# A change to a kernel

A Trainium2 kernel in raw Bass for eight cores. Each change is traced through the code before it is run; then its result is given, and at the end why.

## The reference

~~~python
import math
import jax, jax.numpy as jnp
from jax import lax
import numpy as np
D_MODEL = 1024
BATCH = 4
SEQ = 4096
DEPTH = 1
D_MIX = D_MODEL
W_A = D_MIX // 2
W_B = D_MIX - W_A
CHUNK = 128
HEADS_A = 8
DH_A = W_A // HEADS_A
SPATIAL_INIT_STD = 0.02
S5_GROUP = 16
S5_GROUPS = W_B // S5_GROUP
S5_STATE = 64
DT_MIN = 1e-3
DT_MAX = 1e-1
N_EXPERT_GROUPS = 4
EXPERTS_PER_GROUP = 8
TOP_K = 2
D_EXPERT = 256
PLE_DIM = 256
EPS = 1e-6
kernel_name = "hymba_gmlp_s5_hmoe_block"
def rmsnorm(x, g):
    xf = x.astype(jnp.float32)
    y = xf * lax.rsqrt(jnp.mean(xf * xf, axis=-1, keepdims=True) + EPS)
    return (y * g.astype(jnp.float32)).astype(x.dtype)
def gmlp_mixer(u, v, sgu_gain, w_s, b_s):
    bsz, seq, _ = u.shape
    u = jax.nn.gelu(u)
    v = rmsnorm(jax.nn.gelu(v), sgu_gain)
    v = v.reshape(bsz, seq // CHUNK, CHUNK, HEADS_A, DH_A)
    mask = jnp.tril(jnp.ones((CHUNK, CHUNK), dtype=v.dtype))
    z = jnp.einsum('hts,bcshd->bcthd', w_s * mask, v) + b_s.T[None, None, :, :, None]
    return u * z.reshape(bsz, seq, W_A)
def s5_mixer(s, a_re, a_im, log_dt, b_re, b_im, c_re, c_im, d_skip, w_glu, b_glu):
    dtype = s.dtype
    f32 = jnp.float32
    bsz, seq, _ = s.shape
    sf = s.astype(f32)
    lam = lax.complex(a_re.astype(f32), a_im.astype(f32))
    dt = jnp.exp(log_dt.astype(f32))[:, None]
    a_bar = jnp.exp(lam * dt)
    b_mat = lax.complex(b_re.astype(f32), b_im.astype(f32))
    b_bar = ((a_bar - 1.0) / lam)[..., None] * b_mat
    ug = sf.reshape(bsz, seq, S5_GROUPS, S5_GROUP).astype(jnp.complex64)
    bu = jnp.einsum('gpc,bsgc->bsgp', b_bar, ug)
    a_seq = jnp.broadcast_to(a_bar, bu.shape)
    def combine(left, right):
        a_l, b_l = left
        a_r, b_r = right
        return a_r * a_l, a_r * b_l + b_r
    _, states = lax.associative_scan(combine, (a_seq, bu), axis=1)
    c_mat = lax.complex(c_re.astype(f32), c_im.astype(f32))
    y = jnp.einsum('gcp,bsgp->bsgc', c_mat, states).real.reshape(bsz, seq, W_B)
    y = jax.nn.gelu(y + d_skip.astype(f32) * sf)
    gl = y @ w_glu.astype(f32) + b_glu.astype(f32)
    out = gl[..., :W_B] * jax.nn.sigmoid(gl[..., W_B:])
    return out.astype(dtype)
def hier_moe(xn, w_coarse, b_coarse, w_fine, b_fine, w_gate_e, w_up_e, w_down_e):
    bsz, seq, d = xn.shape
    n = bsz * seq
    xt = xn.reshape(n, d)
    xf = xt.astype(jnp.float32)
    pc = jax.nn.softmax(xf @ w_coarse.astype(jnp.float32) + b_coarse.astype(jnp.float32), axis=-1)
    g_sel = jnp.argmax(pc, axis=-1)
    p_g = jnp.max(pc, axis=-1)
    lf_all = jnp.einsum('nd,gde->nge', xf, w_fine.astype(jnp.float32)) + b_fine.astype(jnp.float32)
    lf = jnp.take_along_axis(lf_all, g_sel[:, None, None], axis=1)[:, 0]
    pf = jax.nn.softmax(lf, axis=-1)
    top_v, top_i = lax.top_k(pf, TOP_K)
    top_w = top_v / jnp.sum(top_v, axis=-1, keepdims=True) * p_g[:, None]
    comb_e = jnp.sum(jax.nn.one_hot(top_i, EXPERTS_PER_GROUP, dtype=jnp.float32) * top_w[..., None], axis=1)
    comb = (jax.nn.one_hot(g_sel, N_EXPERT_GROUPS, dtype=jnp.float32)[:, :, None] * comb_e[:, None, :]).astype(xt.dtype)
    y = jnp.zeros((n, d), dtype=xt.dtype)
    for g in range(N_EXPERT_GROUPS):
        h = jax.nn.silu(jnp.einsum('nd,edf->nef', xt, w_gate_e[g])) * jnp.einsum('nd,edf->nef', xt, w_up_e[g])
        y = y + jnp.einsum('nef,efd->nd', h * comb[:, g, :, None], w_down_e[g])
    return y.reshape(bsz, seq, d)
def setup_inputs(seed: int = 0) -> dict:
    key = jax.random.key(seed)
    ks = iter(jax.random.split(key, 40))
    L, D = DEPTH, D_MODEL
    G, P, C = S5_GROUPS, S5_STATE, S5_GROUP
    NG, EPG, F = N_EXPERT_GROUPS, EXPERTS_PER_GROUP, D_EXPERT
    nrm = lambda shape, std: jax.random.normal(next(ks), shape, jnp.float32) * std
    gain = lambda shape: 1.0 + nrm(shape, 0.02)
    n_idx = jnp.arange(P, dtype=jnp.float32)
    return {
        "x": nrm((BATCH, SEQ, D), 1.0),
        "p": nrm((L, BATCH, SEQ, PLE_DIM), 1.0),
        "norm1": gain((L, D)),
        "w_in": nrm((L, D, 2 * W_A + W_B), D ** -0.5),
        "sgu_norm": gain((L, W_A)),
        "w_spatial": nrm((L, HEADS_A, CHUNK, CHUNK), SPATIAL_INIT_STD),
        "b_spatial": gain((L, HEADS_A, CHUNK)),
        "a_re": -0.5 + nrm((L, G, P), 0.01),
        "a_im": math.pi * n_idx[None, None, :] + nrm((L, G, P), 0.01),
        "log_dt": jax.random.uniform(next(ks), (L, G), jnp.float32, math.log(DT_MIN), math.log(DT_MAX)),
        "b_re": nrm((L, G, P, C), (2 * C) ** -0.5),
        "b_im": nrm((L, G, P, C), (2 * C) ** -0.5),
        "c_re": nrm((L, G, C, P), (2 * P) ** -0.5),
        "c_im": nrm((L, G, C, P), (2 * P) ** -0.5),
        "d_skip": nrm((L, W_B), 1.0),
        "w_glu": nrm((L, W_B, 2 * W_B), W_B ** -0.5),
        "b_glu": nrm((L, 2 * W_B), 0.02),
        "out_norm_a": gain((L, W_A)),
        "out_norm_b": gain((L, W_B)),
        "w_out": nrm((L, D_MIX, D), D_MIX ** -0.5),
        "norm2": gain((L, D)),
        "w_coarse": nrm((L, D, NG), D ** -0.5),
        "b_coarse": nrm((L, NG), 0.01),
        "w_fine": nrm((L, NG, D, EPG), D ** -0.5),
        "b_fine": nrm((L, NG, EPG), 0.01),
        "w_gate_e": nrm((L, NG, EPG, D, F), D ** -0.5),
        "w_up_e": nrm((L, NG, EPG, D, F), D ** -0.5),
        "w_down_e": nrm((L, NG, EPG, F, D), F ** -0.5),
        "norm3": gain((L, D)),
        "w_ple_gate": nrm((L, D, D), D ** -0.5),
        "w_ple_proj": nrm((L, PLE_DIM, D), PLE_DIM ** -0.5),
        "final_norm": gain((D,)),
    }
def reference(x, p, norm1, w_in, sgu_norm, w_spatial, b_spatial, a_re, a_im, log_dt,
              b_re, b_im, c_re, c_im, d_skip, w_glu, b_glu, out_norm_a, out_norm_b,
              w_out, norm2, w_coarse, b_coarse, w_fine, b_fine, w_gate_e, w_up_e,
              w_down_e, norm3, w_ple_gate, w_ple_proj, final_norm):
    h = x
    for i in range(DEPTH):
        hn = rmsnorm(h, norm1[i])
        proj = hn @ w_in[i]
        u = proj[..., :W_A]
        v = proj[..., W_A:2 * W_A]
        s = proj[..., 2 * W_A:]
        o_a = gmlp_mixer(u, v, sgu_norm[i], w_spatial[i], b_spatial[i])
        o_b = s5_mixer(s, a_re[i], a_im[i], log_dt[i], b_re[i], b_im[i], c_re[i], c_im[i],
                       d_skip[i], w_glu[i], b_glu[i])
        mix = jnp.concatenate([rmsnorm(o_a, out_norm_a[i]), rmsnorm(o_b, out_norm_b[i])], axis=-1)
        h = h + mix @ w_out[i]
        h = h + hier_moe(rmsnorm(h, norm2[i]), w_coarse[i], b_coarse[i], w_fine[i], b_fine[i],
                         w_gate_e[i], w_up_e[i], w_down_e[i])
        gate = jax.nn.sigmoid(rmsnorm(h, norm3[i]) @ w_ple_gate[i])
        h = h + gate * (p[i] @ w_ple_proj[i])
    return rmsnorm(h, final_norm)
~~~

## The kernel

This version passes the check below. Parts that the changes do not touch are left out, as marked.

~~~python
import math
import numpy as np
import ml_dtypes
from contextlib import ExitStack
import concourse.bass as bass
import concourse.mybir as mybir
from concourse.bass_utils import run_bass_kernel_spmd
F32 = mybir.dt.float32
BF16 = mybir.dt.bfloat16
I32 = mybir.dt.int32
AF = mybir.ActivationFunctionType
ALU = mybir.AluOpType
SAME_ENG_WAIT = True
N_DMA_SEMS = 124
DMA_CLS = {"hw": (0, 12), "sw": (12, 8), "w0": (20, 8), "wl": (28, 8), "gat": (36, 4), "sct": (40, 4), "out": (44, 8), "xgat": (52, 2), "xsct": (54, 2), "xwl": (56, 2)}
for _e in range(32):
    DMA_CLS[f"xg{_e}"] = (60 + 2 * _e, 1)
    DMA_CLS[f"xs{_e}"] = (61 + 2 * _e, 1)
NO_HALO = False
NE = 32
NB = 10
NBB = 7
NCOL = 152
NTAIL = 24
BASE = 16512
TOP = 229344
WSZ = 128 * 6144
EPS = 1e-6
NTOK = 2048
GELU = AF.Gelu_apprx_tanh
def _is_psum_key(k):
    if isinstance(k, tuple):
        k = k[0]
    return isinstance(k, str) and k.startswith("ps")
# ... lines 35 to 37 left out
    def __init__(self, ap, keys):
        self.ap = ap
        self.keys = tuple(keys) if isinstance(keys, (list, tuple)) else (keys,)
    def __getitem__(self, idx):
        return V(self.ap[idx], self.keys)
    def rk(self, *keys):
        return V(self.ap, keys)
    def re(self, pattern, **kw):
        return V(self.ap.rearrange(pattern, **kw), self.keys)
    def bc(self, shape):
        return V(self.ap.broadcast_to(list(shape)), self.keys)
    def us(self, d):
        return V(self.ap.unsqueeze(d), self.keys)
class Mem:
    def __init__(self, lo, hi):
        self.cur = lo
        self.hi = hi
    def take(self, shape, dtype):
        n = 4 if dtype in (F32, I32) else 2
        for d in shape[1:]:
            n *= d
        off = self.cur
        self.cur = off + (n + 31) // 32 * 32
        assert self.cur <= self.hi, (shape, self.cur, self.hi)
        return off
class Prog:
# ... lines 64 to 66 left out
        self.es = ExitStack()
# ... lines 68 to 76 left out
        self.last = {}
        self.dmas_since_barrier = []
    def tile(self, shape, dtype, key=None, es=None):
        self.uid += 1
        name = f"t{self.uid}"
        t = self.nc.alloc_sbuf_tensor_at(name, list(shape), dtype, offset=(es or self.mem).take(shape, dtype))
        return V(t[:], key or name)
    def ptile(self, shape, dtype, key=None, es=None):
        self.uid += 1
        name = f"p{self.uid}"
        t = (es or self.es).enter_context(self.nc.psum_tensor(name, list(shape), dtype))
        return V(t[:], key or name)
    def _s(self, k):
        s = self.st.get(k)
        if s is None:
            s = self.st[k] = {"w": [], "r": [], "war": [], "pw": [], "pr": [], "blk": None}
        if self.blk != s["blk"]:
            if self.blk is not None:
                s["pw"] = list(set(s["pw"] + s["w"]))
                s["pr"] = list(set(s["pr"] + s["r"] + s["war"]))
            s["blk"] = self.blk
        return s
    def add(self, eng, fn, reads=(), writes=(), pwrites=(), is_dma=False, extra_deps=(), cls=None):
        op = Op()
        op.eng = eng
        op.fn = fn
        op.signal = False
        op.seq = 0
        op.is_dma = is_dma
        op.idx = len(self.ops)
        op.blk = self.blk
        deps = set(extra_deps)
        for k in reads:
            s = self._s(k)
            deps.update(s["w"])
            deps.update(s["pw"])
            if _is_psum_key(k):
                for r_ in s["r"] + s["pr"]:
                    if self.ops[r_].eng != eng:
                        deps.add(r_)
            s["r"].append(op.idx)
        for k in writes:
            s = self._s(k)
            for part in ("r", "w", "war", "pr", "pw"):
                deps.update(s[part])
            s["w"] = [op.idx]
            s["r"] = []
            s["war"] = []
            if self.blk is None:
                s["pr"] = []
                s["pw"] = []
        for k in pwrites:
            s = self._s(k)
            if s["r"] or (self.blk is None and s["pr"]):
                s["war"] = list(set(s["r"] + s["w"]))
                s["r"] = []
                s["w"] = []
                if self.blk is None:
                    s["war"] = list(set(s["war"] + s["pr"] + s["pw"]))
                    s["pr"] = []
                    s["pw"] = []
            deps.update(s["pr"])
            deps.update(s["pw"])
            deps.update(s["war"])
            s["w"].append(op.idx)
        deps.discard(op.idx)
        if is_dma:
            cls = cls or ("sw" if eng == "pool" else "hw")
            base, cnt = DMA_CLS[cls]
            k = self.cls_n.get(cls, 0)
            self.cls_n[cls] = k + 1
            op.slot = base + k % cnt
            self.dma_uses[op.slot] += 1
            op.target = 16 * self.dma_uses[op.slot]
            if cls != "w0":
                self.dmas_since_barrier.append(op.idx)
        elif fn is not None:
            self.last[eng] = op.idx
        op.deps = deps
        self.ops.append(op)
        return op
    def barrier(self):
        deps = set(self.last.values()) | set(self.dmas_since_barrier)
        self.dmas_since_barrier = []
        for e in ("pe", "act", "dve", "pool", "sp"):
            self.add(e, None, extra_deps=deps)
        self.st = {k: v for k, v in self.st.items() if k in self.keep}
    def emit(self, final_wait_keys=()):
# ... lines 165 to 167 left out
        def skip_same(dop, op):
            return dop.eng == op.eng and (not op.is_dma) and (dop.eng == "pe" or not SAME_ENG_WAIT)
# ... lines 170 to 181 left out
        sems = {e: self.es.enter_context(nc.semaphore(f"sem_{e}")) for e in engs}
        dsem = [self.es.enter_context(nc.semaphore(f"dsem{i}")) for i in range(N_DMA_SEMS)]
        streams = {e: [op for op in ops if op.eng == e] for e in engs}
        def run(eng_name, eng):
            waited = {}
            def one(op):
# ... lines 188 to 205 left out
                for key, val in need.items():
                    if waited.get(key, 0) >= val:
                        continue
                    waited[key] = val
# ... lines 210 to 222 left out
            def note(op):
                nonlocal done_seq
                if op.is_dma:
                    done_dma[op.slot] = op.target
                elif op.signal:
                    done_seq = op.seq
# ... lines 229 to 261 left out
        with nc.Block() as block:
            @block.tensor
            def _(e):
                run("pe", e)
            @block.scalar
            def _(e):
                run("act", e)
            @block.vector
            def _(e):
                run("dve", e)
            @block.gpsimd
            def _(e):
                for most in (NTOK - 1, 2 * NTOK - 1):
                    self.bounds[most] = e.alloc_register(f"bound{most}")
                    e.reg_mov(self.bounds[most], most)
                run("pool", e)
            @block.sync
            def _(e):
                run("sp", e)
        self.es.close()
    def _rw(self, out, ins, pw):
        reads = []
        for x in ins:
            if isinstance(x, V):
                reads.extend(x.keys)
        if pw:
            return dict(reads=reads, pwrites=list(out.keys))
        return dict(reads=reads, writes=list(out.keys))
    @staticmethod
    def _a(x):
        return x.ap if isinstance(x, V) else x
    def tt(self, out, a, b, op, eng="dve", pw=False):
        self.add(eng, lambda e: e.tensor_tensor(out=out.ap, in0=a.ap, in1=b.ap, op=op), **self._rw(out, (a, b), pw))
    def ts(self, out, a, s1, op0, s2=None, op1=None, eng="dve", pw=False):
        kw = {}
        if op1 is not None:
            kw["op1"] = op1
        self.add(eng, lambda e: e.tensor_scalar(out=out.ap, in0=a.ap, scalar1=self._a(s1), scalar2=self._a(s2), op0=op0, **kw),
                 **self._rw(out, (a, s1, s2), pw))
    def stt(self, out, a, s, b, op0, op1, pw=False):
        self.add("dve", lambda e: e.scalar_tensor_tensor(out=out.ap, in0=a.ap, scalar=self._a(s), in1=b.ap, op0=op0, op1=op1),
                 **self._rw(out, (a, s, b), pw))
    def actf(self, out, a, func, scale=None, bias=None, accum=None, pw=False):
        kw = {}
        if scale is not None:
            kw["scale"] = self._a(scale)
        if bias is not None:
            kw["bias"] = self._a(bias)
        rw = self._rw(out, (a, scale, bias), pw)
        if accum is not None:
            kw["accum_out"] = accum.ap
            rw.setdefault("writes", [])
            rw["writes"] = list(rw["writes"]) + list(accum.keys)
        self.add("act", lambda e: e.activation(out=out.ap, in_=a.ap, func=func, **kw), **rw)
    def cp(self, out, a, eng="dve", pw=False):
        if eng == "act":
            self.add("act", lambda e: e.copy(out=out.ap, in_=a.ap), **self._rw(out, (a,), pw))
        else:
            self.add(eng, lambda e: e.tensor_copy(out=out.ap, in_=a.ap), **self._rw(out, (a,), pw))
    def mm(self, out, lhsT, rhs, start, stop):
        self.add("pe", lambda e: e.matmul(out.ap, lhsT=lhsT.ap, rhs=rhs.ap, start=start, stop=stop),
                 reads=list(lhsT.keys) + list(rhs.keys), pwrites=list(out.keys))
    def tr(self, out, a, ident):
        self.add("pe", lambda e: e.transpose(out=out.ap, in_=a.ap, identity=ident.ap),
                 reads=list(a.keys) + list(ident.keys), pwrites=list(out.keys))
    def scan(self, out, d0, d1, init):
        self.add("dve", lambda e: e.tensor_tensor_scan(out=out.ap, data0=d0.ap, data1=d1.ap, initial=self._a(init),
                                                        op0=ALU.mult, op1=ALU.add),
                 **self._rw(out, (d0, d1, init), True))
    def recip(self, out, a):
        self.add("dve", lambda e: e.reciprocal(out=out.ap, in_=a.ap), **self._rw(out, (a,), False))
    def dma(self, out, a, q="sp", pw=False, cls=None, **kw):
        oap = self._a(out)
        iap = self._a(a)
        rd = list(a.keys) if isinstance(a, V) else []
        wk = list(out.keys) if isinstance(out, V) else ["OUT"]
        which = dict(pwrites=wk) if (pw or not isinstance(out, V)) else dict(writes=wk)
        self.add(q, lambda e: e.dma_start(out=oap, in_=iap, **kw), reads=rd, is_dma=True, cls=cls, **which)
    def gather(self, out, table, idx, most, cls="gat"):
        self.add("pool", lambda e: e.indirect_dma_start(out=out.ap, out_offset=None, in_=table.ap,
                                                        in_offset=bass.IndirectOffsetOnAxis(ap=idx.ap, axis=0),
                                                        bounds_check=self.bounds[most], oob_is_err=False),
                 reads=list(table.keys) + list(idx.keys), writes=list(out.keys), is_dma=True, cls=cls)
    def scatter(self, table, idx, a, most, cls="sct"):
        self.add("pool", lambda e: e.indirect_dma_start(out=table.ap, out_offset=bass.IndirectOffsetOnAxis(ap=idx.ap, axis=0),
                                                        in_=a.ap, in_offset=None, bounds_check=self.bounds[most], oob_is_err=False),
                 reads=list(a.keys) + list(idx.keys), pwrites=list(table.keys), is_dma=True, cls=cls)
def pipeline(nt, stages, t0=0):
    ns = len(stages)
    for step in range(nt - t0 + ns - 1):
        for s_ in reversed(range(ns)):
            t = t0 + step - s_
            if t0 <= t < nt:
                stages[s_](t)
def build_program(nc):
    P = Prog(nc)
    I = {}
    def din(name, shape, dt=F32):
        I[name] = nc.dram_tensor(name, list(shape), dt, kind="ExternalInput").ap()
    din("x", [NTOK, 1024]); din("xprev", [NTOK, 1024]); din("p", [NTOK, 256])
    din("w_in", [1024, 1536]); din("w_glu", [512, 1024]); din("w_out", [1024, 1024])
    din("w_pg", [1024, 1024]); din("w_pp", [256, 1024])
    din("wall", [NE * WSZ])
    din("wr", [1024, 36]); din("br", [1, 36])
    din("gvec", [6, 1024])
    din("bsp", [128, 512]); din("wsT", [8, 128, 128]); din("maskS", [128, 128]); din("gT", [128, 8])
# ... lines 368 to 371 left out
    out_d = nc.dram_tensor("out", [NTOK, 1024], F32, kind="ExternalOutput").ap()
    xnd = V(nc.dram_tensor("xnd", [NTOK, 1024], BF16, kind="Internal").ap(), "xnd")
    hd = nc.dram_tensor("hd", [NTOK, 1024], F32, kind="Internal").ap()
    yd = V(nc.dram_tensor("yd", [2 * NTOK, 1024], F32, kind="Internal").ap(), "yd")
    P.mem = Mem(BASE, TOP)
    ident = P.tile([128, 128], F32, "ident")
    identb = P.tile([128, 128], BF16, "identb")
    P.dma(ident, I["ident"])
    P.cp(identb, ident)
    gbc = P.tile([128, 1024], F32, "gbc")
    mixTb = P.tile([128, 4, NTOK], BF16, "mixTb", es=Mem(TOP - 16384, TOP))
    HLO = P.mem.cur + 32
    es_t = Mem(HLO, TOP)
    wts = P.tile([128, 2, 16], F32, "wts", es=es_t)
    gidx = P.tile([128, NCOL], I32, "gidx", es=es_t)
    sidx = P.tile([128, NCOL], I32, "sidx", es=es_t)
    fl = P.tile([1, 32], I32, "fl", es=es_t)
    tfl = P.tile([1, 1], I32, "tfl", es=es_t)
    tend = P.tile([128, 32], F32, "tend", es=es_t)
    pcol = P.tile([128, 1], F32, "pcol", es=es_t)
    tsrc = P.tile([1, 32], I32, "tsrc", es=es_t)
    for e_ in range(NE):
        P.flags[("x", e_)] = fl[:, e_:e_ + 1]
    P.flags["tail"] = tfl
    HEND = es_t.cur
    def load_gain(row, n=1024, col0=0):
        P.dma(gbc[:, 0:n], I["gvec"][row:row + 1, col0:col0 + n].partition_broadcast(128).rearrange("p a n -> p (a n)"))
    nhalf = P.tile([128, 1], F32, "nhalf")
    P.add("dve", lambda e: e.memset(nhalf.ap, -0.5), writes=["nhalf"])
    def rstd_from_ss(ss, n, tmp, out):
        P.ts(tmp, ss, 1.0 / n, ALU.mult, s2=EPS, op1=ALU.add, eng="pool")
        P.tt(out, tmp, nhalf, ALU.pow, eng="pool")
    def norm_tm(src, dst_bf, scratch, ss, tmp, rstd, lo_bf=None, xf=None):
        P.actf(scratch, src, AF.Square, accum=ss)
        rstd_from_ss(ss, 1024, tmp, rstd)
        if lo_bf is None:
            P.stt(dst_bf, src, rstd, gbc, ALU.mult, ALU.mult)
        else:
            P.stt(xf, src, rstd, gbc, ALU.mult, ALU.mult)
            P.cp(dst_bf, xf, eng="act")
            P.tt(lo_bf, xf, dst_bf, ALU.subtract)
    es_a = Mem(HLO, TOP - 16384)
    sm = lambda shape, key=None, dt=F32: P.tile(shape, dt, key, es=es_a)
    NSEG = 64
    NCH = 128
    rho = P.tile([128, 16], F32, "rho", es=es_a)
    Rr = P.tile([128, 16, NSEG], F32, "Rr", es=es_a); Ri = P.tile([128, 16, NSEG], F32, "Ri", es=es_a)
    QTp = P.tile([128, 32, 2, 128], BF16, "QTp", es=es_a)
    MT = P.tile([128, 32, 128], BF16, "MT", es=es_a)
    PT = P.tile([128, 16, 2, 128], BF16, "PT", es=es_a)
    Wins = P.tile([128, 8, 512], BF16, "Wins", es=es_a)
    P.dma(Wins, I["w_in"][:, 1024:1536].rearrange("(c p) f -> p c f", p=128), q="pool")
    gT1 = P.tile([128, 8], F32, "gT1", es=es_a); P.dma(gT1, I["gT"])
    es_s = Mem(es_a.cur, es_a.hi)
    sm = lambda shape, key=None, dt=F32: P.tile(shape, dt, key, es=es_s)
# ... lines 427 to 434 left out
    def view(t, shape):
        n = 1
        for d in shape[1:]:
            n *= d
        v = t[:, 0:n]
        if len(shape) == 3:
            return v.re("p (a b) -> p a b", a=shape[1])
        if len(shape) == 4:
            return v.re("p (a b c) -> p a b c", a=shape[1], b=shape[2])
        return v
    def newt(shape=(128, 16)):
        return sm(list(shape))
    def cmul(orr, oi, ar, ai, br_, bi_, shape):
        t1, t2, t3, t4 = [view(t, shape) for t in ctmp]
        P.tt(t1, ar, br_, ALU.mult); P.tt(t2, ai, bi_, ALU.mult)
        P.tt(t3, ar, bi_, ALU.mult); P.tt(t4, ai, br_, ALU.mult)
        P.tt(orr, t1, t2, ALU.subtract, pw=True); P.tt(oi, t3, t4, ALU.add, pw=True)
    MAGIC = 12582912.0
# ... lines 453 to 464 left out
    for bit in (16, 8, 4, 2, 1):
        bsel = newt(); P.ts(bsel, mneg, float(1 - bit), ALU.add, s2=0.0, op1=ALU.max)
        bb = newt(); P.ts(bb, bsel, 1.0, ALU.min)
        m2_ = newt(); P.stt(m2_, bb, -float(bit), mneg, ALU.mult, ALU.add); mneg = m2_
# ... lines 469 to 475 left out
    def horner(coefs, u):
        acc = newt(); P.ts(acc, u, coefs[-1], ALU.mult)
        for c in reversed(coefs[1:-1]):
            nxt = newt(); P.stt(nxt, acc, c, u, ALU.add, ALU.mult); acc = nxt
        return acc
# ... lines 481 to 570 left out
    Wglu = P.tile([128, 4, 1024], BF16, "Wglu", es=es_a)
    P.dma(Wglu, I["w_glu"].rearrange("(c p) f -> p c f", p=128), q="pool")
    bglu_bc = P.tile([128, 1024], F32, "bglu_bc", es=es_a)
# ... lines 574 to 578 left out
    xT_blk = P.tile([128, 8, 1024], BF16, "xTblk", es=es_a)
    Zb2 = [P.tile([128, 32, 8, 16], BF16, f"Zb{i}", es=es_a) for i in range(2)]
    Ub2 = [P.tile([128, 32, 128], BF16, f"Ub{i}", es=es_a) for i in range(2)]
    T1 = P.tile([128, 8, NSEG], F32, "T1", es=es_a); T2 = P.tile([128, 8, NSEG], F32, "T2", es=es_a)
    TA = P.tile([128, 8, NSEG], F32, "TA", es=es_a); TB = P.tile([128, 8, NSEG], F32, "TB", es=es_a)
    Xr2 = [P.tile([128, 16, NCH + 1], BF16, f"Xr{i}", es=es_a) for i in range(2)]
    Xi2 = [P.tile([128, 16, NCH + 1], BF16, f"Xi{i}", es=es_a) for i in range(2)]
    xin_r = P.tile([128, 16], F32, "xin_r", es=es_a); xin_i = P.tile([128, 16], F32, "xin_i", es=es_a)
    P.add("dve", lambda e: e.memset(xin_r.ap, 0.0), writes=["xin_r"])
    P.add("dve", lambda e: e.memset(xin_i.ap, 0.0), writes=["xin_i"])
    ds2 = [P.tile([128, 8, 8, 16], BF16, f"ds_bf{i}", es=es_a) for i in range(2)]
    ypre2 = [P.tile([128, 8, 128], F32, f"ypre{i}", es=es_a) for i in range(2)]
    y_bf = P.tile([128, 8, 512], BF16, "y_bf", es=es_a)
    obn = y_bf
    xst = [P.tile([128, 1024], F32, f"xst{i}", es=es_a) for i in range(2)]
    xnb = [P.tile([128, 1024], BF16, f"xnb{i}", es=es_a) for i in range(4)]
    sq_scr = P.tile([128, 1024], BF16, "sq_scr", es=es_a)
    gas = [P.tile([128, 512], F32, f"ga{i}", es=es_a) for i in range(3)]
    gss = [P.tile([128, 512], F32, f"gs{i}", es=es_a) for i in range(3)]
    sst3 = [P.tile([128, 1], F32, f"ssg{i}", es=es_a) for i in range(3)]
    stmp3 = [P.tile([128, 1], F32, f"stg{i}", es=es_a) for i in range(3)]
    srs3 = [P.tile([128, 1], F32, f"srg{i}", es=es_a) for i in range(3)]
    sst = [P.tile([128, 1], F32, f"ss{i}", es=es_a) for i in range(2)]
    stmp = [P.tile([128, 1], F32, f"stmp{i}", es=es_a) for i in range(2)]
    srs = [P.tile([128, 1], F32, f"srs{i}", es=es_a) for i in range(2)]
    cr1 = P.tile([128, 8], F32, "cr1", es=es_a); cr2 = P.tile([128, 8], F32, "cr2", es=es_a)
# ... lines 605 to 610 left out
    def psN_q(q):
        return psN[:, q, :].rk(("psN", q // 2))
    def psN_bank(b_):
        return psN[:, 2 * b_:2 * b_ + 2, :].re("p a b -> p (a b)").rk(("psN", b_))
# ... lines 615 to 617 left out
        t0 = (blk % 2) * 1024
# ... lines 619 to 651 left out
    def A_level1(blk, halves=(0, 1)):
# ... lines 653 to 655 left out
        for hf in halves:
# ... lines 657 to 665 left out
            for seg in range(NCH // NSEG):
# ... lines 667 to 679 left out
                L = NSEG - 1
# ... lines 681 to 690 left out
    def A_out(blk, part):
        t0 = (blk % 2) * 1024
        zb = Zb2[blk % 2]; ub = Ub2[blk % 2]
        Xr = Xr2[blk % 2]; Xi = Xi2[blk % 2]
        yT = ub.re("p (ct j) c -> p ct j c", ct=4)
        if part == 0:
            for ct in range(4):
                def pY(hh, ct=ct):
                    return psZ[hh] if ct % 2 == 0 else (psAf if hh == 0 else psBf)[:, 0:512]
                ds_ = ds2[ct % 2]; yp_ = ypre2[ct % 2]
                for gl in range(8):
# ... lines 702 to 706 left out
                    P.mm(o, ub[:, g, :], MT[:, g, :], False, True)
                P.tt(ds_, zb[:, ct * 8:(ct + 1) * 8], dsk_bc[:, ct * 128:(ct + 1) * 128].re("p (g c) -> p g c", g=8).us(2).bc((128, 8, 8, 16)), ALU.mult, eng="pool")
                ypv = yp_.re("p j (g c) -> p g j c", g=8)
                for hh in range(2):
# ... lines 711 to 719 left out
        def pglu(j, hh):
            return (psZ[hh] if j % 2 == 0 else (psA if hh == 0 else psB)[:, 0, :])
        def g_s0(j):
            for hh in range(2):
                for ct in range(4):
                    P.mm(pglu(j, hh), yT[:, ct, j, :], Wglu[:, ct, hh * 512:(hh + 1) * 512], ct == 0, ct == 3)
        def g_s1(j):
            P.tt(gas[j % 3], pglu(j, 0), bglu_bc[:, 0:512], ALU.add)
            P.tt(gss[j % 3], pglu(j, 1), bglu_bc[:, 512:1024], ALU.add)
            P.actf(gss[j % 3], gss[j % 3], AF.Sigmoid)
        def g_s2(j):
            P.tt(gas[j % 3], gas[j % 3], gss[j % 3], ALU.mult)
            P.actf(sq_scr[:, 0:512], gas[j % 3], AF.Square, accum=sst3[j % 3])
            rstd_from_ss(sst3[j % 3], 512, stmp3[j % 3], srs3[j % 3])
        def g_s3(j):
            P.stt(obn[:, j, :], gas[j % 3], srs3[j % 3], gob_bc, ALU.mult, ALU.mult, pw=True)
        pipeline(8, [g_s0, g_s1, g_s2, g_s3])
        for ct in range(4):
            pq = psN_bank(ct % 2)
            for j in range(8):
                P.tr(pq[:, j * 128:(j + 1) * 128], obn[:, j, ct * 128:(ct + 1) * 128], identb)
            dst = mixTb[:, ct, t0:t0 + 1024].re("p (c j) -> p j c", j=8)
            P.cp(dst, pq.re("p (j c) -> p j c", j=8), eng="act", pw=True)
    if not NO_HALO:
        A_front(0)
        A_front(1)
        A_level1(0)
    A_front(2)
    if not NO_HALO:
        A_level1(1)
    A_front(3)
# ... lines 751 to 754 left out
    A_out(2, 1)
    A_out(3, 0)
    A_out(3, 1)
    P.barrier()
    es_ps.close()
    load_gain(0)
    es_b = Mem(HEND + NBB * 12288, TOP - 16384)
    Winuv = P.tile([128, 8, 1024], BF16, "Winuv", es=es_b)
    Winu = Winuv[:, :, 0:512].rk("Winu"); Winv = Winuv[:, :, 512:1024].rk("Winv")
    P.dma(Winu, I["w_in"][:, 0:512].rearrange("(c p) f -> p c f", p=128), q="pool")
    P.dma(Winv, I["w_in"][:, 512:1024].rearrange("(c p) f -> p c f", p=128), q="pool")
    Wout = P.tile([128, 8, 1024], BF16, "Wout", es=es_b)
    P.dma(Wout, I["w_out"].rearrange("(c p) f -> p c f", p=128), q="pool")
    wring = P.tile([128, NB * 6144], BF16, "wring", es=Mem(HEND, TOP))
    P.keep = {("W", k) for k in range(NB)}
    def wload(e_):
        k = e_ % NB
        P.dma(wring[:, k * 6144:(k + 1) * 6144].rk(("W", k)), I["wall"][e_ * WSZ:(e_ + 1) * WSZ].rearrange("(p n) -> p n", p=128),
              q="pool", cls="w0", max_dma_last_dim=8192)
    bsp = P.tile([128, 512], F32, "bsp", es=es_b); P.dma(bsp, I["bsp"])
    sgu_bc = P.tile([128, 512], F32, "sgu_bc", es=es_b)
    P.dma(sgu_bc, I["gvec"][5:6, 0:512].partition_broadcast(128).rearrange("p a n -> p (a n)"))
    goa_bc = P.tile([128, 512], F32, "goa_bc", es=es_b)
    P.dma(goa_bc, I["gvec"][4:5, 0:512].partition_broadcast(128).rearrange("p a n -> p (a n)"))
    wsTf = P.tile([128, 8, 128], F32, "wsTf", es=es_b)
    P.dma(wsTf, I["wsT"].rearrange("h s t -> s h t"))
    maskS = P.tile([128, 128], F32, "maskS", es=es_b); P.dma(maskS, I["maskS"])
    wsTb = P.tile([128, 8, 128], BF16, "wsTb", es=es_b)
    P.tt(wsTb, wsTf, maskS.us(1).bc((128, 8, 128)), ALU.mult)
    def ring(n, shape, dt, name):
        return [P.tile(shape, dt, f"{name}{i}", es=es_b) for i in range(n)]
# ... lines 786 to 791 left out
    sqb = P.tile([128, 1024], BF16, "sqb", es=es_b)
    NS = 3
# ... lines 794 to 803 left out
    def rstd3(j, t, n):
        rstd_from_ss(ssb[j][t % NS], n, stb[j][t % NS], srb[j][t % NS])
    def hdr(t):
        return V(hd[t * 128:(t + 1) * 128, :], ("hd", t))
    def b_s0(t):
        P.dma(xsb[t % 2], I["x"][t * 128:(t + 1) * 128, :])
        P.actf(sqb, xsb[t % 2], AF.Square, accum=ssb[0][t % NS])
        rstd3(0, t, 1024)
    def b_s1(t):
        P.stt(xnbt[t % 2], xsb[t % 2], srb[0][t % NS], gbc, ALU.mult, ALU.mult)
        for dc in range(8):
            P.tr(psTt[:, dc, :], xnbt[t % 2][:, dc * 128:(dc + 1) * 128], identb)
    def b_s1b(t):
        P.cp(xnTt[t % 2], psTt, eng="dve")
    def b_s2(t):
        for dc in range(8):
            P.mm(psU[t % 2], xnTt[t % 2][:, dc, :], Winu[:, dc, :], dc == 0, dc == 7)
        for dc in range(8):
            P.mm(psV, xnTt[t % 2][:, dc, :], Winv[:, dc, :], dc == 0, dc == 7)
    def b_s3(t):
        P.actf(vg[t % 2], psV, GELU)
        P.actf(ug[t % 3], psU[t % 2], GELU)
        P.actf(sqb[:, 0:512], vg[t % 2], AF.Square, accum=ssb[1][t % NS])
        rstd3(1, t, 512)
    def b_s4(t):
        P.stt(vbf[t % 2], vg[t % 2], srb[1][t % NS], sgu_bc, ALU.mult, ALU.mult)
        for hh in range(8):
            P.mm(psZ[:, hh * 64:(hh + 1) * 64], wsTb[:, hh, :], vbf[t % 2][:, hh * 64:(hh + 1) * 64], True, True)
    def b_s5(t):
        P.tt(oa[t % 2], psZ, bsp, ALU.add)
        P.tt(oa[t % 2], oa[t % 2], ug[t % 3], ALU.mult)
        P.actf(sqb[:, 0:512], oa[t % 2], AF.Square, accum=ssb[2][t % NS])
        rstd3(2, t, 512)
    def b_s6(t):
        P.stt(oan[t % 2], oa[t % 2], srb[2][t % NS], goa_bc, ALU.mult, ALU.mult)
        for ct in range(4):
            P.tr(psX[:, ct, :], oan[t % 2][:, ct * 128:(ct + 1) * 128], identb)
    def b_s6b(t):
        P.cp(mTa[t % 2], psX[:, 0:4, :], eng="act")
        P.dma(xsb2[t % 2], I["x"][t * 128:(t + 1) * 128, :])
    def b_s7(t):
        cols = slice(t * 128, (t + 1) * 128)
        for hh in range(2):
            o = psD[:, hh * 512:(hh + 1) * 512]
            for kk in range(8):
                lhs = mTa[t % 2][:, kk, :] if kk < 4 else mixTb[:, kk - 4, cols]
                P.mm(o, lhs, Wout[:, kk, hh * 512:(hh + 1) * 512], kk == 0, kk == 7)
        P.tt(hst[t % 2], xsb2[t % 2], psD, ALU.add)
        P.dma(hdr(t), hst[t % 2])
        if t % 2 == 0 and t // 2 < NBB:
            wload(t // 2)
    pipeline(16, [b_s0, b_s1, b_s1b, b_s2, b_s3, b_s4, b_s5, b_s6, b_s6b, b_s7])
    P.barrier()
    es_ps.close()
    RLO = HEND + NB * 12288
    es_m = Mem(RLO, TOP)
    ring = wring
    for e_ in range(NBB, NB):
        wload(e_)
    load_gain(1)
    es_n = Mem(RLO, TOP)
    br_bc = P.tile([128, 36], F32, "br_bc", es=es_n)
    P.dma(br_bc, I["br"].partition_broadcast(128).rearrange("p a n -> p (a n)"))
    cst = P.tile([128, 384], F32, "cst", es=es_n)
    P.dma(cst, I["cst"])
    logit = P.tile([128, 16, 36], F32, "logit", es=es_n)
    es_r = Mem(es_n.cur, TOP)
    wrf = P.tile([128, 8, 36], F32, "wrf", es=es_n)
    P.dma(wrf, I["wr"].rearrange("(c p) f -> p c f", p=128))
    wrh = P.tile([128, 8, 36], BF16, "wrh", es=es_n); wrl = P.tile([128, 8, 36], BF16, "wrl", es=es_n)
    P.cp(wrh, wrf); P.tt(wrl, wrf, wrh, ALU.subtract)
    def ringn(n, shape, dt, name):
        return [P.tile(shape, dt, f"{name}{i}", es=es_n) for i in range(n)]
    xfs = ringn(3, [128, 1024], F32, "xf")
    sq2 = P.tile([128, 1024], BF16, "sq2", es=es_n)
# ... lines 879 to 885 left out
    psLG = [P.ptile([128, 512], F32, f"psLG{i}", es=es_ps) for i in range(2)]
    hin = ringn(4, [128, 1024], F32, "hin")
    def hk2(t):
        return hin[t % 4]
    def n_sg(t):
        P.dma(hin[t % 4], hdr(t))
    def n_s0(t):
        P.actf(sq2, hk2(t), AF.Square, accum=ss2[t % 3])
        rstd_from_ss(ss2[t % 3], 1024, st2[t % 3], sr2[t % 3])
    def n_s1(t):
        P.stt(xfs[t % 3], hk2(t), sr2[t % 3], gbc, ALU.mult, ALU.mult)
        P.cp(xhi[t % 3], xfs[t % 3], eng="act")
        P.dma(V(xnd.ap[t * 128:(t + 1) * 128, :], "xnd"), xhi[t % 3], pw=True)
        P.tt(xlo[t % 2], xfs[t % 3], xhi[t % 3], ALU.subtract)
    def n_s2(t):
        for dc in range(8):
            P.tr(psH[t % 2][:, dc, :], xhi[t % 3][:, dc * 128:(dc + 1) * 128], identb)
        for dc in range(8):
            P.tr(psLo[t % 2][:, dc, :], xlo[t % 2][:, dc * 128:(dc + 1) * 128], identb)
    def n_s2b(t):
        P.cp(hiTt[t % 2], psH[t % 2], eng="act")
        P.cp(loTt[t % 2], psLo[t % 2], eng="dve")
    def n_s3(t):
        terms = []
        for dc in range(8):
            terms += [(hiTt[t % 2][:, dc, :], wrh[:, dc, :]), (hiTt[t % 2][:, dc, :], wrl[:, dc, :]), (loTt[t % 2][:, dc, :], wrh[:, dc, :])]
        for n_, (l_, r_) in enumerate(terms):
            P.mm(psLG[t % 2][:, 0:36], l_, r_, n_ == 0, n_ == len(terms) - 1)
        P.tt(logit[:, t, :], psLG[t % 2][:, 0:36], br_bc, ALU.add, pw=True)
    pipeline(16, [n_sg, lambda t: None, n_s0, n_s1, n_s2, n_s2b, n_s3])
    P.barrier()
    es_ps.close()
    rt = lambda shape, dt=F32: P.tile(shape, dt, None, es=es_r)
    AXX = mybir.AxisListType.X
    def reduce_x(out, in_, op):
        P.add("dve", lambda e: e.tensor_reduce(out=out.ap, in_=in_.ap, axis=AXX, op=op),
              reads=list(in_.keys), writes=list(out.keys))
# ... lines 923 to 926 left out
    onesb = rt([128, 128], BF16)
    P.add("pool", lambda e: e.memset(onesb.ap, 1.0), writes=list(onesb.keys))
    ones32 = rt([128, 32])
    P.add("pool", lambda e: e.memset(ones32.ap, 1.0), writes=list(ones32.keys))
    S4 = (128, 16, 4); S8 = (128, 16, 8)
    def onehot_max(src, desc, shape, mx):
        reduce_x(mx, src, ALU.max)
        ge = rt(list(shape)); P.tt(ge, src, mx.us(2).bc(shape), ALU.is_ge)
        P.tt(ge, ge, desc.us(1).bc(shape), ALU.mult)
        mk = rt([128, 16]); reduce_x(mk, ge, ALU.max)
        oh = rt(list(shape)); P.tt(oh, desc.us(1).bc(shape), mk.us(2).bc(shape), ALU.is_equal)
        return oh
# ... lines 939 to 945 left out
    SGE = (128, 16, 4, 8)
# ... lines 947 to 973 left out
    HB = 63.5 / 128
    na = rt([128, 32]); P.ts(na, psNe[:, 0:32], 1.0 / 128, ALU.mult, s2=HB, op1=ALU.add)
    nb = rt([128, 32]); P.ts(nb, na, MAGIC2, ALU.add)
    tnum = rt([128, 32]); P.ts(tnum, nb, -MAGIC2 - 4.0, ALU.add, s2=0.0, op1=ALU.max)
    P.scan(tend, ones32, tnum, 0.0)
    tb = rt([128, 32]); P.tt(tb, tend, tnum, ALU.subtract)
    P.stt(tb, tb, 128.0, e256, ALU.mult, ALU.subtract)
    adj = rt([128, 32]); P.ts(adj, tb, 7680.0, ALU.add)
    P.ts(fl, psNe[0:1, 0:32], -256.0, ALU.add, s2=0.0, op1=ALU.max)
    P.cp(tfl, tend[0:1, 31:32])
    S32 = (128, 16, 32)
# ... lines 985 to 999 left out
    RH = [rt([128, 8, NCOL]) for _ in range(2)]
# ... lines 1001 to 1012 left out
    P.cp(sidx, row, eng="act")
# ... lines 1014 to 1017 left out
    def ringm(n, shape, dt, name):
        return [P.tile(shape, dt, f"{name}{i}", es=es_m) for i in range(n)]
    NXG = 3
    stg = ringm(3, [128, 2048], F32, "stg")
    xg = ringm(NXG, [128, 2, 1024], BF16, "xg")
    xgT = ringm(2, [128, 8, 256], BF16, "xgT")
    gsb = ringm(2, [128, 512], BF16, "gsb")
    heT = ringm(2, [128, 2, 256], BF16, "heT")
    ysb = ringm(4, [128, 1024], F32, "ysb")
    xgX = ringm(1, [128, 2, 1024], BF16, "xgX")[0]
    xgTX = ringm(1, [128, 8, 256], BF16, "xgTX")[0]
    heTX = ringm(1, [128, 2, 256], BF16, "heTX")[0]
    es_ps = ExitStack()
    psXg = [P.ptile([128, 8, 128], BF16, f"psXg{i}", es=es_ps) for i in range(2)]
# ... lines 1032 to 1034 left out
    for t_ in xg + [xgX]:
        P.add("pool", lambda e, t_=t_: e.memset(t_.ap, 0.0), writes=[(t_.keys[0], 0), (t_.keys[0], 1)])
    yn = [0]
    def half(t_, c):
        return t_[:, c, :].rk((t_.keys[0], c))
    def c_t(src, dst, nc_):
        for c in range(nc_):
            for dc in range(8):
                P.tr(psXg[c][:, dc, :], half(src, c)[:, dc * 128:(dc + 1) * 128], identb)
            P.cp(dst[:, :, c * 128:(c + 1) * 128], psXg[c], pw=True)
    def c_u(k, xT_, dst, b, n=256):
        for a, ps in ((0, psG[b]), (1, psU[b])):
            for ft in range(2):
                for dc in range(8):
                    c0 = k * 6144 + a * 2048 + dc * 256 + ft * 128
                    P.mm(ps[:, ft, 0:n], ring[:, c0:c0 + 128].rk(("W", k)), xT_[:, dc, 0:n], dc == 0, dc == 7)
        g_ = gsb[b].re("p (a n) -> p a n", a=2)[:, :, 0:n]
        P.actf(g_, psG[b][:, :, 0:n], AF.Silu)
        P.tt(dst[:, :, 0:n], g_, psU[b][:, :, 0:n], ALU.mult)
    def c_d(k, hT_, c, col, scls):
        w = ring[:, k * 6144 + 4096:(k + 1) * 6144].rk(("W", k))
        y_ = ysb[yn[0] % 4]
        yn[0] += 1
        for hh in range(2):
            for ft in range(2):
                c0 = ft * 1024 + hh * 512
                P.mm(psY[hh], hT_[:, ft, c * 128:(c + 1) * 128], w[:, c0:c0 + 512], ft == 0, ft == 1)
            P.cp(y_[:, hh * 512:(hh + 1) * 512], psY[hh], eng=("dve" if hh == 0 else "act"), pw=True)
        P.scatter(yd, sidx[:, col:col + 1], y_, 2 * NTOK - 1, cls=scls)
    def extra(cols, blk, k, gcls, scls):
        P.blk = blk
        n_ = len(cols)
        for c in range(n_):
            P.gather(half(xgX, c), xnd, gidx[:, cols[c]:cols[c] + 1], NTOK - 1, cls=gcls)
        c_t(xgX, xgTX, n_)
        c_u(k, xgTX, heTX, 0, 128 * n_)
        for c in range(n_):
            c_d(k, heTX, c, cols[c], scls)
        P.blk = None
    Wpg = ring[:, 12288:20480].re("p (c f) -> p c f", c=8).rk("Wpg")
    Wpp = ring[:, 20480:22528].re("p (c f) -> p c f", c=2).rk("Wpp")
    pieces = [(e_, j) for e_ in range(NB, NE) for j in range(3)]
    when = {}
    for e_ in range(NB, NE):
        when.setdefault(max(e_ - NB, (e_ - NB + 1) * (NE - 3) // (NE - NB)), []).append(e_)
    nst = [0]
    def stage_piece():
        n = nst[0]
        if n >= len(pieces):
            return
        nst[0] += 1
        e_, j = pieces[n]
        src = I["wall"][e_ * WSZ:(e_ + 1) * WSZ].rearrange("(p n) -> p n", p=128)[:, j * 2048:(j + 1) * 2048]
        P.dma(stg[n % 3], src, cls="wl")
    def cast_expert(e_):
        k = e_ % NB
        for j in range(3):
            n = (e_ - NB) * 3 + j
            st = stg[n % 3]
            c0 = k * 6144 + j * 2048
            for q in range(2):
                on_dve = (j == 0) or (j == 2 and q == 0)
                P.cp(ring[:, c0 + q * 1024:c0 + (q + 1) * 1024].rk(("W", k)), st[:, q * 1024:(q + 1) * 1024], eng=("dve" if on_dve else "act"), pw=True)
            stage_piece()
    for _ in range(3):
        stage_piece()
    def m_w(e_):
        for c in range(2):
            P.gather(half(xg[e_ % NXG], c), xnd, gidx[:, 2 * e_ + c:2 * e_ + c + 1], NTOK - 1)
    def m_t(e_):
        c_t(xg[e_ % NXG], xgT[e_ % 2], 2)
    def m_u(e_):
        c_u(e_ % NB, xgT[e_ % 2], heT[e_ % 2], e_ % 2)
    def m_d(e_):
        for c in range(2):
            c_d(e_ % NB, heT[e_ % 2], c, 2 * e_ + c, "sct")
        extra([64 + 2 * e_, 65 + 2 * e_], ("x", e_), e_ % NB, f"xg{e_}", f"xs{e_}")
        for f_ in when.get(e_, []):
            cast_expert(f_)
        if e_ == 24:
            P.dma(Wpg.rk("Wpg", ("W", 2), ("W", 3)), I["w_pg"].rearrange("(c p) f -> p c f", p=128), q="pool")
            P.dma(Wpp.rk("Wpp", ("W", 3)), I["w_pp"].rearrange("(c p) f -> p c f", p=128), q="pool")
    nop = lambda i: None
    assert NE % NB == 2
    pipeline(NE, [m_w, nop, m_t, m_u, m_d])
    P.blk = "tail"
    tcol = P.tile([128, 1], F32, "tcol", es=es_m)
    tcolb = P.tile([128, 1], BF16, "tcolb", es=es_m)
    tcm = P.tile([128, 32], F32, "tcm", es=es_m)
    P.ts(tcm, tend, pcol, ALU.is_le)
    P.add("dve", lambda e: e.tensor_reduce(out=tcol.ap, in_=tcm.ap, axis=mybir.AxisListType.X, op=ALU.add),
          reads=list(tcm.keys), writes=list(tcol.keys))
    P.ts(tcolb, tcol, float(NE - 1), ALU.min)
    P.mm(psY[0][0:1, 0:32], tcolb, identb[:, 0:32], True, True)
    P.ts(tsrc, psY[0][0:1, 0:32], float(WSZ), ALU.mult)
    def tload(i):
        k = i % 2
        def fn(e):
            with e.register(f"tl{i}") as r:
                e.reg_load(r, tsrc.ap[0:1, i:i + 1])
                v = bass.RuntimeValue.of_register_unchecked(r, min_val=0, max_val=(NE - 1) * WSZ)
                ins = e.dma_start(out=ring.ap[:, k * 6144:(k + 1) * 6144], in_=I["wall"][bass.ds(v, WSZ)].rearrange("(p n) -> p n", p=128),
                                  max_dma_last_dim=8192)
                got = e.get_value_cache().lookup(v * 4)
                if got is not None:
                    e.free_register(got.val)
            return ins
        P.add("pool", fn, reads=list(tsrc.keys), writes=[("W", k)], is_dma=True, cls="xwl")
    for i in range(NTAIL):
        tload(i)
        extra([128 + i], "tail", i % 2, "xgat", "xsct")
        P.blk = "tail"
    P.blk = None
    P.keep = set()
# ... lines 1149 to 1151 left out
    NH = 9
    load_gain(2)
    gbc2 = P.tile([128, 1024], F32, "gbc2", es=es_3)
    P.dma(gbc2, I["gvec"][3:4, :].partition_broadcast(128).rearrange("p a n -> p (a n)"))
    def ring3(n, shape, dt, name):
        return [P.tile(shape, dt, f"{name}{i}", es=es_3) for i in range(n)]
# ... lines 1158 to 1161 left out
    sq3 = P.tile([128, 1024], BF16, "sq3", es=es_3)
# ... lines 1163 to 1171 left out
    def hk_(t):
        return hrow[t % NH]
    ygs = [ring3(2, [128, 1024], F32, f"yg{k}_") for k in range(2)]
    def c_sg(t):
        P.dma(pst[t % 3], I["p"][t * 128:(t + 1) * 128, :])
        P.dma(hk_(t), hdr(t))
        for k in range(2):
            P.dma(ygs[k][t % 2], V(yd.ap[k * NTOK + t * 128:k * NTOK + (t + 1) * 128, :], "yd"))
    def c_s0(t):
        for k in range(2):
            P.stt(hk_(t), ygs[k][t % 2], wts[:, k, t:t + 1], hk_(t), ALU.mult, ALU.add)
        P.actf(sq3, hk_(t), AF.Square, accum=ss3[0][t % NS3])
        rstd_from_ss(ss3[0][t % NS3], 1024, st3[0][t % NS3], sr3[0][t % NS3])
    def c_s1(t):
        P.stt(xh3[t % 2], hk_(t), sr3[0][t % NS3], gbc, ALU.mult, ALU.mult)
        P.cp(pbf[t % 2], pst[t % 3], eng="act")
        for dc in range(8):
            P.tr(psT3[t % 2][:, dc, :], xh3[t % 2][:, dc * 128:(dc + 1) * 128], identb)
        for kk in range(2):
            P.tr(pslot(t)[:, kk, :], pbf[t % 2][:, kk * 128:(kk + 1) * 128], identb)
    def pslot(t):
        b = 2 * (t % 2)
        return psP3[:, b:b + 2, :]
    def c_s1b(t):
        P.cp(x3T[t % 2], psT3[t % 2], eng="act")
        P.cp(pTt[t % 2], pslot(t), eng="act")
    def c_s2(t):
        for hh in range(2):
            hs = slice(hh * 512, (hh + 1) * 512)
            g_ = psGt[(2 * t + hh) % 3]
            for dc in range(8):
                P.mm(g_, x3T[t % 2][:, dc, :], Wpg[:, dc, hs], dc == 0, dc == 7)
            for kk in range(2):
                P.mm(psPp[hh], pTt[t % 2][:, kk, :], Wpp[:, kk, hs], kk == 0, kk == 1)
            P.actf(gts[t % 2][:, hs].rk(("gts", t % 2, hh)), g_, AF.Sigmoid)
            P.tt(gts[t % 2][:, hs].rk(("gts", t % 2, hh)), gts[t % 2][:, hs].rk(("gts", t % 2, hh)), psPp[hh], ALU.mult)
    def c_s3(t):
        P.tt(hk_(t), hk_(t), gts[t % 2].rk(("gts", t % 2, 0), ("gts", t % 2, 1)), ALU.add, eng="pool")
    def c_s4(t):
        P.actf(sq3, hk_(t), AF.Square, accum=ss3[1][t % NS3])
        rstd_from_ss(ss3[1][t % NS3], 1024, st3[1][t % NS3], sr3[1][t % NS3])
    def c_s5(t):
        P.stt(ost[t % 2], hk_(t), sr3[1][t % NS3], gbc2, ALU.mult, ALU.mult)
        P.dma(out_d[t * 128:(t + 1) * 128, :], ost[t % 2])
# ... lines 1216 to 1218 left out
    P.emit(final_wait_keys=["OUT"])
# ... lines 1220 to 1237 left out
def _pg(a):
    return np.ascontiguousarray(a.reshape(16, 2, 64).transpose(1, 2, 0).reshape(128, 16))
def _pgc(a):
    return np.ascontiguousarray(a.reshape(16, 2, 64, 16).transpose(1, 2, 0, 3).reshape(128, 256))
# ... lines 1242 to 1276 left out
def run(inputs, cores=8):
    nc = bass.Bass("TRN2", target_bir_lowering=False)
    build_program(nc)
    in_maps = make_in_maps(inputs)[:cores]
    res = run_bass_kernel_spmd(nc, in_maps, core_ids=list(range(cores)))
    return res.results
def kernel(**inputs):
    results = run(inputs)
    out = np.zeros((4, 4096, 1024), np.float32)
    for c in range(8):
        b, half = c // 2, c % 2
        out[b, half * NTOK:(half + 1) * NTOK] = results[c]["out"]
    return out
~~~

## The check

Each version is built for the chip and then run in the instruction-level simulator with its race detector on. The run must end, and the outputs must be finite and agree with the reference within bounds. A version can fail by a data race, a semaphore race, a deadlock, NaN or inf, wrong values, a read of memory that it has not written, or a refusal by the build. The simulator fills memory that was never written with NaN and refuses most reads of bytes that still belong to an earlier tile. The race detector takes semaphore waits and drains, with what follows from them, as order. Queue order serves between TensorE's matmuls and transposes, except in the row-tile case below; on another engine it does not order a compute instruction's write after an earlier compute instruction's read, whatever the distance. It also counts as data races, when nothing orders them, two engines on one PSUM bank and 32-partition quadrant, reads included; two matmuls from different row tiles of one tiling mode into one bank and quadrant; and two Pool instructions in which different Q7 cores both read or both write the same 16 partitions, the cores being counted from each operand's start partition. A wait on an engine's compute instruction covers its earlier compute instructions. Most reads of SBUF or PSUM bytes last written under another tensor's name are refused, padding included.

## Change 1, to the kernel above

~~~diff
--- before.py
+++ after.py
@@ -346,13 +346,15 @@
         self.add("pool", lambda e: e.indirect_dma_start(out=table.ap, out_offset=bass.IndirectOffsetOnAxis(ap=idx.ap, axis=0),
                                                         in_=a.ap, in_offset=None, bounds_check=self.bounds[most], oob_is_err=False),
                  reads=list(a.keys) + list(idx.keys), pwrites=list(table.keys), is_dma=True, cls=cls)
-def pipeline(nt, stages, t0=0):
+def pipeline(nt, stages, t0=0, last=None):
     ns = len(stages)
     for step in range(nt - t0 + ns - 1):
         for s_ in reversed(range(ns)):
             t = t0 + step - s_
             if t0 <= t < nt:
                 stages[s_](t)
+        if last is not None and step >= t0 + ns - 1:
+            last(step - ns + 1)
 def build_program(nc):
     P = Prog(nc)
     I = {}
@@ -393,6 +395,7 @@
     for e_ in range(NE):
         P.flags[("x", e_)] = fl[:, e_:e_ + 1]
     P.flags["tail"] = tfl
+    wrf = P.tile([128, 8, 36], F32, "wrf", es=es_t)
     HEND = es_t.cur
     def load_gain(row, n=1024, col0=0):
         P.dma(gbc[:, 0:n], I["gvec"][row:row + 1, col0:col0 + n].partition_broadcast(128).rearrange("p a n -> p (a n)"))
@@ -758,6 +761,7 @@
     P.barrier()
     es_ps.close()
     load_gain(0)
+    P.dma(wrf, I["wr"].rearrange("(c p) f -> p c f", p=128))
     es_b = Mem(HEND + NBB * 12288, TOP - 16384)
     Winuv = P.tile([128, 8, 1024], BF16, "Winuv", es=es_b)
     Winu = Winuv[:, :, 0:512].rk("Winu"); Winv = Winuv[:, :, 512:1024].rk("Winv")
@@ -770,7 +774,7 @@
     def wload(e_):
         k = e_ % NB
         P.dma(wring[:, k * 6144:(k + 1) * 6144].rk(("W", k)), I["wall"][e_ * WSZ:(e_ + 1) * WSZ].rearrange("(p n) -> p n", p=128),
-              q="pool", cls="w0", max_dma_last_dim=8192)
+              q="pool", cls="w0", max_dma_last_dim=1024)
     bsp = P.tile([128, 512], F32, "bsp", es=es_b); P.dma(bsp, I["bsp"])
     sgu_bc = P.tile([128, 512], F32, "sgu_bc", es=es_b)
     P.dma(sgu_bc, I["gvec"][5:6, 0:512].partition_broadcast(128).rearrange("p a n -> p (a n)"))
@@ -858,8 +862,6 @@
     RLO = HEND + NB * 12288
     es_m = Mem(RLO, TOP)
     ring = wring
-    for e_ in range(NBB, NB):
-        wload(e_)
     load_gain(1)
     es_n = Mem(RLO, TOP)
     br_bc = P.tile([128, 36], F32, "br_bc", es=es_n)
@@ -868,8 +870,6 @@
     P.dma(cst, I["cst"])
     logit = P.tile([128, 16, 36], F32, "logit", es=es_n)
     es_r = Mem(es_n.cur, TOP)
-    wrf = P.tile([128, 8, 36], F32, "wrf", es=es_n)
-    P.dma(wrf, I["wr"].rearrange("(c p) f -> p c f", p=128))
     wrh = P.tile([128, 8, 36], BF16, "wrh", es=es_n); wrl = P.tile([128, 8, 36], BF16, "wrl", es=es_n)
     P.cp(wrh, wrf); P.tt(wrl, wrf, wrh, ALU.subtract)
     def ringn(n, shape, dt, name):
@@ -889,6 +889,8 @@
         return hin[t % 4]
     def n_sg(t):
         P.dma(hin[t % 4], hdr(t))
+        if t % 4 == 2 and NBB + t // 4 < NB:
+            wload(NBB + t // 4)
     def n_s0(t):
         P.actf(sq2, hk2(t), AF.Square, accum=ss2[t % 3])
         rstd_from_ss(ss2[t % 3], 1024, st2[t % 3], sr2[t % 3])
@@ -1042,12 +1044,13 @@
             for dc in range(8):
                 P.tr(psXg[c][:, dc, :], half(src, c)[:, dc * 128:(dc + 1) * 128], identb)
             P.cp(dst[:, :, c * 128:(c + 1) * 128], psXg[c], pw=True)
-    def c_u(k, xT_, dst, b, n=256):
+    def c_u(k, xT_, b, n=256):
         for a, ps in ((0, psG[b]), (1, psU[b])):
             for ft in range(2):
                 for dc in range(8):
                     c0 = k * 6144 + a * 2048 + dc * 256 + ft * 128
                     P.mm(ps[:, ft, 0:n], ring[:, c0:c0 + 128].rk(("W", k)), xT_[:, dc, 0:n], dc == 0, dc == 7)
+    def c_g(dst, b, n=256):
         g_ = gsb[b].re("p (a n) -> p a n", a=2)[:, :, 0:n]
         P.actf(g_, psG[b][:, :, 0:n], AF.Silu)
         P.tt(dst[:, :, 0:n], g_, psU[b][:, :, 0:n], ALU.mult)
@@ -1067,7 +1070,8 @@
         for c in range(n_):
             P.gather(half(xgX, c), xnd, gidx[:, cols[c]:cols[c] + 1], NTOK - 1, cls=gcls)
         c_t(xgX, xgTX, n_)
-        c_u(k, xgTX, heTX, 0, 128 * n_)
+        c_u(k, xgTX, k % 2, 128 * n_)
+        c_g(heTX, k % 2, 128 * n_)
         for c in range(n_):
             c_d(k, heTX, c, cols[c], scls)
         P.blk = None
@@ -1104,19 +1108,22 @@
     def m_t(e_):
         c_t(xg[e_ % NXG], xgT[e_ % 2], 2)
     def m_u(e_):
-        c_u(e_ % NB, xgT[e_ % 2], heT[e_ % 2], e_ % 2)
+        c_u(e_ % NB, xgT[e_ % 2], e_ % 2)
+    def m_g(e_):
+        c_g(heT[e_ % 2], e_ % 2)
     def m_d(e_):
         for c in range(2):
             c_d(e_ % NB, heT[e_ % 2], c, 2 * e_ + c, "sct")
         extra([64 + 2 * e_, 65 + 2 * e_], ("x", e_), e_ % NB, f"xg{e_}", f"xs{e_}")
-        for f_ in when.get(e_, []):
-            cast_expert(f_)
         if e_ == 24:
             P.dma(Wpg.rk("Wpg", ("W", 2), ("W", 3)), I["w_pg"].rearrange("(c p) f -> p c f", p=128), q="pool")
             P.dma(Wpp.rk("Wpp", ("W", 3)), I["w_pp"].rearrange("(c p) f -> p c f", p=128), q="pool")
+    def m_c(e_):
+        for f_ in when.get(e_, []):
+            cast_expert(f_)
     nop = lambda i: None
     assert NE % NB == 2
-    pipeline(NE, [m_w, nop, m_t, m_u, m_d])
+    pipeline(NE, [m_w, nop, m_t, m_u, m_g, m_d], last=m_c)
     P.blk = "tail"
     tcol = P.tile([128, 1], F32, "tcol", es=es_m)
     tcolb = P.tile([128, 1], BF16, "tcolb", es=es_m)
~~~

### Trace

1. The hunks, in diff order.
 - `pipeline` gains `last`, called after every stage of a step, with argument `step - ns + 1`.
 - `wrf` (8*36*4 = 1152 bytes) moves from `es_n` to `es_t`, so `HEND` and everything based on it rises by 1152.
 - Its load moves to just after the phase A barrier.
 - `wload` uses `max_dma_last_dim=1024`.
 - The loads of experts 7, 8 and 9 move into `n_sg`.
 - `c_u` is split into `c_u` (matmuls into `psG[b]`, `psU[b]`) and `c_g` (Silu, multiply).
 - `extra` uses bank pair `k % 2` instead of 0.
 - `m_u` is split into `m_u` and `m_g`.
 - `cast_expert` leaves `m_d` for `m_c`, passed as `last`; the pipeline now has six stages.

2. Does `last` get the right argument? With `t0=0, ns=6, nt=32` there are 37 steps, 0 to 36. The condition `step >= 5` gives arguments 0 to 31, so `m_c(e)` runs at step e+5, the step of `m_d(e)`, but after all stages of that step. Other callers pass no `last`.

3. `wrf` placement. `es_t` starts at `HLO`, whose bytes phase A also uses through `es_a = Mem(HLO, ...)`. The load comes after `P.barrier()`, which waits on the last instruction of each engine and on the listed DMAs, so phase A accesses are finished. In phase B the ring starts at `HEND`, above `wrf`, and `es_b` is higher still. The readers, `P.cp(wrh, wrf)` and the `wrl` subtract, come after the phase B barrier. The load's class is "hw", so it is in `dmas_since_barrier` and that barrier waits for it. The bytes are written under the name that is read.

4. Space. `P.mem` before `HLO`: 16512 + 512 + 256 + 4096 = 21376, so `HLO` is 21408. `es_t` was 128+608+608+128+32+128+32+128 = 1792 and is now 2944; `HEND` = 24352.
 - `es_m`: `RLO` = 24352 + 122880 = 147232. Its tiles are stg 24576, xg 12288, xgT 8192, gsb 2048, heT 2048, ysb 16384, xgX 4096, xgTX 4096, heTX 1024 and the tail's 192, or 74944 in all. The end is 222176, below 229344.
 - `es_b` starts at 24352 + 86016 = 110368 and may reach 212960. The printed tiles take 47616 bytes, sqb included; the rings in lines 786 to 791 and 794 to 803 are left out, so this total cannot be formed and is not guessed.

5. `wload` split. A row of 6144 elements per partition is cut at 1024 instead of not at all: more descriptors, 6 per partition row, 768 pieces in all if the limit counts elements. The source is contiguous and the destination range is the same. The DMA still casts F32 to BF16 from Pool, which the Trainium skill states is the required issuer for a cast. Nothing in the addresses changes.

6. Moved `wload` in `n_sg`. `t % 4 == 2 and 7 + t // 4 < 10`: t=2 gives 7, t=6 gives 8, t=10 gives 9, t=14 gives 10 and is refused by the condition. Slots 7 to 9 lie above the phase B start of `es_b`, but the barrier precedes the loads, and `es_n` starts at `RLO` above slot 9. Class "w0" is outside the barrier's list, yet `P.keep` retains `("W", k)`, so the first `c_u` on slot 7 depends on its load. Closed.

7. PSUM pairs. At step s the order is `m_d(s-5)`, `m_g(s-4)`, `m_u(s-3)`, `m_t(s-2)`, `m_w(s)`, then `m_c(s-5)`. Does `extra` inside `m_d(e)` destroy a result not yet consumed? At its time `m_u(e+1)` is pending in pair (e+1)%2, while `m_g(e)` emptied pair e%2 in the previous step. `extra` uses `k % 2` with k = e%10, so its pair is e%2, the free one. Then `m_g(e+1)` reads the other pair and `m_u(e+2)` overwrites pair e%2 after `extra`. At e=9, k=9 gives 1; at e=10, k=0 gives 0: parity holds. Keys of `psG`, `psU` and `gsb` carry the waits, conditional blocks included through `pr` and `pw`; how `emit` counts skipped blocks is left out. The old pair 0 would have clobbered `m_u(e+1)` at odd e, so the parity line is what makes the split work.

8. Other rings under the longer pipeline.
 - `heT`: `m_g(e)` writes slot e%2 at step e+4, `m_d(e)` reads at e+5, before `m_g(e+1)`, which uses the other slot.
 - `xgT`: `m_t(e)` at e+2, `m_u(e)` at e+3; `m_t(e+2)` comes at e+4.
 - `xg`: gathered at e, read at e+2; slot e%3 is gathered again at e+3.
 - `Wpg`, `Wpp` at `m_d(24)` use slots 2 and 3, last needed by experts 22 and 23, whose `m_d` is over.

9. The cast deadline. `m_u(f)` runs at step f+3. `cast_expert(f)` runs in `m_c(e)` at step e+5, after that step's `m_u`. So is e+5 < f+3, that is e <= f-3, for every f? From `max(e_ - NB, (e_ - NB + 1) * (NE - 3) // (NE - NB))`, that is max(f-10, (f-9)*29//22):
 - f=10: 29//22 = 1, limit 7.
 - f=20: 319//22 = 14, limit 17.
 - f=28: 551//22 = 25, limit 25.
 - f=29: 580//22 = 26, limit 26.
 - f=30: 609//22 = 27, limit 27.
 - f=31: 638//22 = 29, limit 28. It fails.

10. Step 34 followed. The order is `m_d(29)`, `m_g(30)`, `m_u(31)`, then `m_c(29)` with `cast_expert(31)`. `m_u(31)` reads slot 31%10 = 1, which still holds expert 21, cast at `m_c(15)`. In the old pipeline the cast sat in `m_d(29)` at step 33, before `m_u(31)` at 34. Now the gate and up matmuls for columns 62 and 63 use expert 21's weights.

11. Does that surface as a race or a hang? The matmuls append to the readers of `("W", 1)`; the casts use `pwrites`, which move those readers into `war` and wait on them. The order is therefore enforced, but it is the wrong order. Slot 1 holds finite, written bytes under the same tensor. `m_d(31)` at step 36 then uses expert 31's down weights, and `extra` for 31 uses all of expert 31, so a mixed product reaches the scatter.

12. Size. Expert 31 serves about a sixteenth of the tokens (two of eight in one of four groups). Its main columns, up to 256 tokens, get an unrelated hidden vector in place of the right one. That contribution, weighted by roughly a quarter, is an appreciable fraction of those rows of the residual, far above BF16 rounding. The exact bounds are not printed.

13. Weighing. The stale read of slot 1 at step 34 is certain on every schedule, and no earlier hunk was found to fail first. The remaining doubt is the unprinted `es_b` total and the tolerance. The forecast is finite but wrong values.

Verdict before the run: it gives wrong values (chance of passing: 5 in 100).

### Result

The version gave wrong values.

~~~text
output 0 (4, 4096, 1024): relative error 2.572e-02 (under 2e-2 is asked for); farthest at (1, 2846, 385): 0.46366041898727417 for -0.6842072010040283
~~~

## Trying a fix

Steps 9 and 10 found this fault. The relative error 2.572e-02 against 2e-2, and finite values such as 0.4637 for -0.6842 at (1, 2846, 385), fit an expert product with another expert's weights. The `when` line must keep every cast at most at f-3.

~~~diff
--- before.py
+++ after.py
@@ -1081,5 +1081,5 @@
     when = {}
     for e_ in range(NB, NE):
-        when.setdefault(max(e_ - NB, (e_ - NB + 1) * (NE - 3) // (NE - NB)), []).append(e_)
+        when.setdefault(max(e_ - NB, (e_ - NB + 1) * (NE - 4) // (NE - NB)), []).append(e_)
     nst = [0]
     def stage_piece():
~~~

With `NE - 4`, expert 31 is cast at 22*28//22 = 28, its limit, and 30, 29 and 28 at 26, 25 and 24, within 27, 26 and 25. The slope is above 1, so smaller f has more room. The lower bound f-10 stays, so `m_d(f - 10)` has read its slot. Piece order, tiles and semaphores are unchanged. The remaining doubt is a second numerical fault hidden behind this one, which nothing in the message suggests. Chance of passing: 94 in 100.

The patched version passed the check.

The run confirms that casting expert 31 no later than `m_c(28)`, step 33, is enough to pass; the patched version was not run on a chip. The patch cures the fault and adds no barrier. It keeps the six stages and `last=m_c`, and only moves some casts to an earlier step. Expert 31 has no slack left. Calling `m_c` ahead of the step's `m_u` would be another place to mend. No hunk was tested alone.

## Why change 1 failed

The rule comes from the code: dependencies follow issue order in `add`, so the wait on `("W", 1)` protects the old weights and cannot supply the new ones. Before the change `m_u(f)` also fell in step f+3, but the cast sat in `m_d(29)`, step 33, one step ahead of `m_u(31)`. A chip would compute the same wrong product (not run).

The trace in hindsight. The forecast was right, by the real cause. Step 9 decided it, with the limit f-3 against the scheduled 29 for expert 31, and step 10 holds as well. Recounted over all 22 experts, expert 31 is the only one that is late. Step 7's waits on `psG` and `psU` rest on left-out declarations, and step 12's size was an estimate. The result settles the tolerance doubt. The patched version keeps the `es_b` layout and passes, so that doubt closes as well.

To carry over. When a pipeline gains a stage or a refill moves to the end of a step, recompute for every item, the last included, whether the refill is still issued before its first reader, since tracked dependencies preserve issue order even when that order is wrong.
